# A change to a kernel

A Trainium2 kernel in Tile for eight cores. Each change is traced through the code before it is run; then its result is given, and at the end why.

## The inputs

From the reference program:

~~~python
D_MODEL = 1024
BATCH = 1
SEQ = 256
DEPTH = 2
CHUNK = 64
EPS = 1e-6
N_BRANCHES = 2
D_CONV = D_MODEL
CONV_KERNEL = 31
D_POOL = D_MODEL
POOL_WINDOWS = (2, 4, 8, 16)
N_POOL_GROUPS = len(POOL_WINDOWS)
POOL_GROUP = D_POOL // N_POOL_GROUPS
D_IN = 2 * D_CONV + D_POOL + N_BRANCHES * D_MODEL
N_MOD = 6
PEER_HEADS = 8
PEER_NKEYS = 128
PEER_EXPERTS = PEER_NKEYS * PEER_NKEYS
PEER_DKEY = 256
PEER_DHALF = PEER_DKEY // 2
PEER_TOPK = 16
PEER_BLOCK = 128
kernel_name = "hybrid_gated_conv_pool_peer_encoder"
_drawn_inputs = setup_float32
def setup_float32(seed: int = 0) -> dict:
    key = jax.random.key(0)
    ks = jax.random.split(key, 24)
    f32 = jnp.float32
    L, D = DEPTH, D_MODEL
    nrm = lambda k, shape, s: jax.random.normal(k, shape, f32) * s
    return {
        "x": nrm(ks[0], (BATCH, SEQ, D), 1.0),
        "c": nrm(ks[1], (BATCH, D), 1.0),
        "ada_w": nrm(ks[2], (L, D, N_MOD * D), 0.5 * D ** -0.5),
        "ada_b": nrm(ks[3], (L, N_MOD * D), 0.02),
        "norm1_g": 1.0 + nrm(ks[4], (L, D), 0.05),
        "w_in": nrm(ks[5], (L, D, D_IN), D ** -0.5),
        "b_in": nrm(ks[6], (L, D_IN), 0.02),
        "conv_w": nrm(ks[7], (L, CONV_KERNEL, D_CONV), CONV_KERNEL ** -0.5),
        "conv_b": nrm(ks[8], (L, D_CONV), 0.02),
        "conv_ln_g": 1.0 + nrm(ks[9], (L, D_CONV), 0.05),
        "conv_ln_b": nrm(ks[10], (L, D_CONV), 0.02),
        "w_conv_out": nrm(ks[11], (L, D_CONV, D), D_CONV ** -0.5),
        "pool_w": nrm(ks[12], (L, N_POOL_GROUPS, POOL_GROUP, POOL_GROUP), POOL_GROUP ** -0.5),
        "pool_scale": 0.5 + nrm(ks[13], (L, D_POOL), 0.1),
        "w_out": nrm(ks[14], (L, D, D), D ** -0.5),
        "b_out": nrm(ks[15], (L, D), 0.02),
        "norm2_g": 1.0 + nrm(ks[16], (L, D), 0.05),
        "peer_wq": nrm(ks[17], (L, D, PEER_HEADS * PEER_DKEY), D ** -0.5),
        "peer_keys": nrm(ks[18], (L, PEER_HEADS, 2, PEER_NKEYS, PEER_DHALF), PEER_DHALF ** -0.5),
        "peer_u": nrm(ks[19], (L, PEER_EXPERTS, D), D ** -0.5),
        "peer_v": nrm(ks[20], (L, PEER_EXPERTS, D), 1.0),
        "final_g": 1.0 + nrm(ks[21], (D,), 0.05),
    }
def setup_float32(seed=0):
    import zlib
    import numpy as np
    out = dict(_drawn_inputs(seed))
    spreads = {}
    factors = {'b_in': 3.423, 'conv_b': 2.781, 'conv_ln_b': 3.377}
    for name, (base, spread) in spreads.items():
        noise = np.random.default_rng([zlib.crc32(name.encode()), seed]).standard_normal(out[name].shape)
        drawn = base * np.exp(spread * noise) if base else spread * noise
        out[name] = __import__('jax').numpy.asarray(drawn.astype(out[name].dtype))
    for name, factor in factors.items():
        out[name] = (out[name] * factor).astype(out[name].dtype)
    return out
def setup_inputs():
    return {k: jnp.asarray(v).astype(jnp.bfloat16) for k, v in setup_float32(0).items()}
~~~

## The kernel

This version passes the check below. Parts that the changes do not touch are left out, as marked.

~~~python
import numpy as np
import ml_dtypes
from concourse import mybir
import concourse.bass as bass
BF = mybir.dt.bfloat16
F32 = mybir.dt.float32
H16 = mybir.dt.float16
I32 = mybir.dt.int32
A = mybir.AluOpType
# ... lines 10 to 16 stand in the diff
NCELL = sum((a1 - a0) * nb for a0, a1, nb in CELLS)
def input_shard_spec():
    return {
        "ada_w": (None, None, C8),
        "ada_b": (None, C8),
        "conv_w": (None, None, C8),
# ... lines 23 to 26 left out
        "pool_w": (None, ("core_a", "core_b"), None, "hbm"),
# ... lines 28 to 42 left out
            out[g, t, t] -= 1.0
    return out.astype(ml_dtypes.bfloat16)
def kernel(tc, ins, outs):
    nc = tc.nc
# ... lines 47 to 53 stand in the diff
    iota = np.tile(np.arange(128), (128, 1))
    cmpc = np.zeros((128, 2, 16, 16), np.float32)
    cmpc[:, 0] = np.arange(16) * 16
    cmpc[:, 1] = np.arange(16)
# ... lines 58 to 69 left out
    idb_d = nc.inline_tensor(np.eye(128).astype(ml_dtypes.bfloat16), name="identb")
    from contextlib import ExitStack
    ET = mybir.EngineType
    with ExitStack() as es:
        cp = es.enter_context(tc.sbuf_pool(name="const", bufs=1))
        wp = es.enter_context(tc.sbuf_pool(name="w", bufs=1))
        ip = es.enter_context(tc.sbuf_pool(name="inter", bufs=1))
        pp = es.enter_context(tc.psum_pool(name="ps", bufs=1))
        es.enter_context(tc.manual_schedule(engines={ET.PE, ET.DVE, ET.Activation, ET.Pool, ET.SP}))
        def ps(tag, shape, dt=F32, bufs=2):
# ... lines 80 to 86 stand in the diff
                tot += n
                if tot > limit:
                    tc.add_manual_dep(i.ins, inst.ins.name, SYNC)
                    break
            flight.append((i, nbytes))
            return i
        W = [dict(), dict()]
        done = set()
        KB = 1024
        def load_ada(l):
            t = wp.tile([128, 8, 768], BF, name=f"ada{l}", tag="ada")
            for h in range(3):
                ld(
                    t[:, :, 256 * h : 256 * h + 256],
                    ins["ada_w"][l].rearrange("(k p) q -> p k q", p=128)[:, :, 256 * h : 256 * h + 256],
                    512 * KB,
                )
            W[l]["ada"] = t
        def load_win(l):
# ... lines 106 to 112 stand in the diff
            t = wp.tile([128, 8, 256], BF, name=f"wpp{l}", tag="wn", bufs=2)
            ld(t[:], src[:, :, 2, bass.ds((pid // 2) * 256, 256)], 512 * KB)
            W[l]["wpp"] = t
            t = wp.tile([128, 2, 128], BF, name=f"plw{l}", tag="plw", bufs=1)
            ld(t[:], ins["pool_w"][l, 0].rearrange("(h p) q -> p h q", p=128), 64 * KB)
# ... lines 118 to 124 stand in the diff
            ld(t[:], ins["peer_wq"][l].rearrange("(k p) q -> p k q", p=128), 512 * KB)
            W[l]["wq"] = t
            t = wp.tile([128, 2, 128], BF, name=f"keys{l}", tag="keys", bufs=1)
            ld(t[:], ins["peer_keys"][l, 0].rearrange("s n k -> n s k"), 64 * KB)
            W[l]["keys"] = t
        def load_u(l, i):
            t = wp.tile([128, 1024], BF, name=f"un{l}_{i}", tag="un", bufs=6)
            ld(t[:], ins["peer_u"][l, i * 128 : (i + 1) * 128, :], 256 * KB)
            W[l].setdefault("un", []).append(t)
        def load_v(l, i):
            t = wp.tile([128, 1024], BF, name=f"v{l}_{i}", tag="v", bufs=16)
            ld(t[:], ins["peer_v"][l, i * 128 : (i + 1) * 128, :], 256 * KB)
            W[l].setdefault("v", []).append(t)
        spq = []
        def later(fn, *need):
            spq.append((fn, need))
        def pump():
            while spq and all(n in done for n in spq[0][1]):
# ... lines 143 to 153 stand in the diff
        def rowload(w, name, ap, n, q=None):
            r = used[w]
# ... lines 156 to 195 stand in the diff
        later(lambda: load_sq(1, "wco", "w_conv_out"), "wo0")
        later(lambda: load_sq(1, "wo", "w_out"), "wo0")
        for i in range(16):
            later(lambda i=i: load_u(1, i), f"u0_{i + 10}" if i < 6 else f"u1_{i - 6}")
        for i in range(16):
            later(lambda i=i: load_v(1, i), "v0_1")
        idf = blob_t[:, 0:128].bitcast(F32)
# ... lines 203 to 208 stand in the diff
        class Chan:
            def __init__(self, l):
                R = self.R = {}
                p = "r_"
                if l == 0:
                    R["mg0"] = tile_i([128, 8, 6], F32, "mg0")
                    R["mg1"] = tile_i([128, 8, 6], F32, "mg1")
                    xa = tile_i([128, 2, 8, 128], H16, "xga")
# ... lines 217 to 225 left out
                R["sv"] = tile_i([128, 8, 256], H16, f"svg{l}", "svg")
# ... lines 227 to 245 left out
            def gather(self, n, src, pattern="R p f -> S p R f"):
                inc = self.cc.remote_dma_broadcast_einops(self.aps[n], src, remote_sem=self.sem[n], repeat=pattern)
                self.cc.wait_inc(self.sem[n], inc, acquire=[self.aps[n]])
                return self.aps[n]
            def a2a(self, n, src, pattern):
                inc = self.cc.remote_dma_broadcast_einops(self.aps[n], src, remote_sem=self.sem[n], rearrange=pattern)
                self.cc.wait_inc(self.sem[n], inc, acquire=[self.aps[n]])
                return self.aps[n]
        x0a = tile_i([128, 8, 128], H16, "x0a")
        x0b = tile_i([128, 8, 128], H16, "x0b")
        ch = Chan(0)
        ones = cp.tile([128, 1], BF, name="ones")
        V.memset(ones[:], 1.0 / 1024)
        cols = cp.tile([128, 128], F32, name="cols")
        colb = cp.tile([128, 128], F32, name="colb")
        def col(name, i, n=1):
            w, r = ro[name]
            return (cols if w == "a" else colb)[:, r + i : r + i + n]
        ct_p = ps("sm", [128, 8], BF)
# ... lines 265 to 270 stand in the diff
        V.tensor_mul(cact[:], ctb[:], csg[:])
        rowload("b", "n2", ins["norm2_g"].rearrange("l (k p) -> (l k) p", p=128), 16)
        rowload("b", "lg", ins["conv_ln_g"], 2)
        rowload("b", "lb", ins["conv_ln_b"], 2)
# ... lines 275 to 283 stand in the diff
            for j in js:
                V.tensor_scalar(W[l]["dg"][:, j, :], idb[:], col("cw", 31 * l + j), None, A.mult)
        ec = cp.tile([128, 16], F32, name="ec")
        V.memset(ec[:], float(np.e))
        mhalf = cp.tile([128, 2], F32, name="mhalf")
        V.memset(mhalf[:], -0.5)
        def rms(out, ssum):
            n = ssum.shape[-1]
            V.tensor_scalar(ssum, ssum, 0.0, EPS, A.max, A.add)
            G.tensor_tensor(out, ssum, mhalf[:, 0:n], A.pow)
        def rowbc(out_ps, colap):
            T.matmul(out_ps, colap.broadcast_to([128, 128]), idf, start=True, stop=True)
        def rowbc2(rt, tag="sm"):
            p = ps(tag, [128, 256])
# ... lines 298 to 309 stand in the diff
            else:
                V.tensor_copy(out, in_)
        def mod_send(l):
            ada = W[l]["ada"]
            mp = ps("sm", [128, 6])
            for i in range(6):
                for k in range(8):
                    T.matmul(
                        mp[:, i : i + 1],
                        ada[:, k, i * 128 : (i + 1) * 128],
                        cact[:, k : k + 1],
                        start=(k == 0),
                        stop=(k == 7),
                    )
            ml = tile_i([128, 6], F32, f"ml{l}")
            V.tensor_add(ml[:], mp[:], col("ada_b", 6 * l, 6))
            W[l]["m"] = ch.gather(f"mg{l}", ml[:]).rearrange("p r i -> p (r i)")
            done.add(f"mod{l}")
            pump()
        def mod_first(l):
            d, m = W[l], W[l]["m"]
            d["A1"] = tile_i([128, 8], F32, f"A1_{l}")
            V.scalar_tensor_tensor(d["A1"][:], m[:, 8:16], 1.0, col("n1", 8 * l, 8), A.add, A.mult)
            d["sh1"] = tile_i([128, 8], H16, f"sh1_{l}")
            V.tensor_copy(d["sh1"][:], m[:, 0:8])
        def mod_rest(l):
# ... lines 336 to 341 left out
            for nm, o in (("g1", 16), ("g2", 40)):
# ... lines 343 to 345 left out
                V.tensor_reduce(d[nm][:], tmp[:], axis=X, op=A.add)
            d["gb"] = tile_i([128, 1], F32, f"gb{l}")
            V.tensor_mul(d["gb"][:], d["g1"][:], col("bo", l))
        def bias_z(l, ns=(0, 1, 2, 3)):
            d = W[l]
            bp = ps("sm", [128, 4])
            if "bz" not in d:
                d["bz"] = tile_i([128, 4], F32, f"bz{l}")
            w, o = ro["b_in"]
            for n in ns:
                for k in range(8):
# ... lines 357 to 363 stand in the diff
                T.transpose(tp[:, k * 128 : (k + 1) * 128], src(k), idb[:])
            evac(eng, dst, tp[:])
        def pool_t(l, e0="a", e1="a"):
            d = W[l]
            d["wpt"] = wp.tile([128, 2, 1024], BF, name=f"wpt{l}", tag="wpt", bufs=1)
            for h, e in ((0, e0), (1, e1)):
                tr8(lambda k: d["wpp"][:, k, h * 128 : (h + 1) * 128], e, d["wpt"][:, h, :])
        def pool_w(l):
            d = W[l]
            d["wpool"] = wp.tile([128, 8, 128], H16, name=f"wpoolh{l}", tag="wpool", bufs=1)
            for q in range(2):
                wps = ps("tr", [128, 4, 128])
                for kk in range(4):
                    k = q * 4 + kk
                    for h in range(2):
                        T.matmul(
                            wps[:, kk, :],
                            d["wpt"][:, h, k * 128 : (k + 1) * 128],
                            d["plw"][:, h, :],
                            start=(h == 0),
                            stop=(h == 1),
                        )
                evac("a" if q else "v", d["wpool"][:, q * 4 : q * 4 + 4, :], wps[:])
            done.add(f"pool{l}")
            pump()
        def keys_t(l, e0="a", e1="v"):
            d = W[l]
            d["wqt"] = wp.tile([128, 2, 1024], BF, name=f"wqt{l}", tag="wpt", bufs=1)
            for h, e in ((0, e0), (1, e1)):
                tr8(lambda k: d["wq"][:, k, h * 128 : (h + 1) * 128], e, d["wqt"][:, h, :])
            kp = ps("tr", [128, 256], BF)
            for h in range(2):
# ... lines 396 to 405 stand in the diff
                    for h in range(2):
                        T.matmul(
                            mpp[:, kk, h * 128 : (h + 1) * 128],
                            d["wqt"][:, h, k * 128 : (k + 1) * 128],
                            d["kt"][:, h, :],
                            start=True,
                            stop=True,
                        )
                for kk in range(2):
                    k = 2 * q + kk
                    if kk:
# ... lines 417 to 422 stand in the diff
                    T.matmul(
                        qp[:, h : h + 1],
                        d["wq"][:, k, h * 128 : (h + 1) * 128],
                        d["sh2h"][:, k : k + 1],
                        start=(k == 0),
                        stop=(k == 7),
                    )
            qs = tile_i([128, 2], H16, f"qs{l}", "qs")
            V.tensor_copy(qs[:], qp[:])
            bp = ps("sm", [128, 256])
            for h in range(2):
                T.matmul(
                    bp[:, h * 128 : (h + 1) * 128],
                    qs[:, h : h + 1].broadcast_to([128, 128]),
                    d["kt"][:, h, :],
                    start=True,
# ... lines 439 to 445 stand in the diff
        def U(n, engs="av"):
            for j in range(n):
                l, i = uq_.pop(0)
                t = wp.tile([128, 8, 128], BF, name=f"ut{l}_{i}", tag="ut", bufs=16)
                un = W[l]["un"][i]
                tr8(lambda k: un[:, k * 128 : (k + 1) * 128], engs[j % len(engs)], t[:].rearrange("p k e -> p (k e)"))
                W[l].setdefault("ut", []).append(t)
                done.add(f"u{l}_{i}")
                pump()
        xr = tile_i([128, 256], F32, "xr")
        def sumsq(bs, n):
            sq = tile_i([128, 256], BF, f"sq{n}", "sq", 2)
            st = tile_i([128, 2], F32, f"st{n}", "st", 2)
            sp = ps("sm", [128, 2])
# ... lines 460 to 465 left out
        FILL = {}
        def fill(key):
            for f in FILL.get(key, ()):
                f()
        def scale_x(l, xg, bs):
            d = W[l]
            if "hA" not in d:
                d["hA"] = tile_i([128, 8, 256], H16, f"hA{l}", "hA")
            for k in range(8):
                o = d["hA"][:, k, :].rearrange("p (b t) -> p b t", b=2)
                for b in bs:
                    V.tensor_scalar(o[:, b], xg(b)[:, k, :], d["A1"][:, k : k + 1], None, A.mult)
        def z_mm(l, dst, ns, lo, hi):
            d = W[l]
            for k in range(8):
                for n in ns:
                    T.matmul(dst[n][:, lo:hi], d["win"][:, n, k, :], d["hA"][:, k, lo:hi], start=(k == 0), stop=(k == 7))
        def row_rms(l, rt):
            rb_p = rowbc2(rt)
# ... lines 485 to 511 stand in the diff
            sig(0)
            zev(1)
            V.scalar_tensor_tensor(up[:, 30:286], zz[:, 1, :], d["bz"][:, 1:2], sg[:, 0, :], A.add, A.mult)
            fill((l, "preconv"))
# ... lines 516 to 521 stand in the diff
            sig(3)
            fill((l, "conv"))
            uc = tile_i([128, 256], H16, f"uc{l}", "uc")
            uq = tile_i([128, 256], BF, f"uq{l}", "sq", 2)
            V.tensor_scalar(uc[:], cv[:], col("cb", l), None, A.add)
            S.activation(uq[:], cv[:], F.Square, bias=col("cb", l))
            sp = ps("sm", [128, 4])
            for q, u in enumerate((uc, uq)):
                for b in range(2):
                    T.matmul(sp[:, 2 * q + b : 2 * q + b + 1], u[:, b * 128 : (b + 1) * 128], ones[:], start=True, stop=True)
# ... lines 532 to 552 left out
            sv = tile_i([128, 256], H16, f"svv{l}", "sx", 2)
            V.tensor_mul(sv[:], nf[:], nsg[:])
            svg = ch.gather("sv", sv[:])
            fill((l, "sv"))
            pt = tile_i([128, 2, 128], H16, f"pt{l}", "nsg")
            for b in range(2):
                zq = ps("mm", [128, 128])
                for k in range(8):
                    T.matmul(
                        zq[:], d["hA"][:, k, b * 128 : (b + 1) * 128], d["wpool"][:, k, :], start=(k == 0), stop=(k == 7)
                    )
                S.activation(pt[:, b, :], zq[:], F.Copy, scale=rt[:, b : b + 1])
            fill((l, "sv2"))
            po = ps("mm", [128, 256])
# ... lines 567 to 579 stand in the diff
            xa = tile_i([128, 256], F32, f"xa{l}", "f1", 2)
            V.tensor_scalar(xa[:], xr[:], d["gb"][:], None, A.add)
            fill((l, "y"))
            op = ps("mm", [128, 256])
            for k in range(8):
                T.matmul(op[:], d["wo"][:, k, :], yg[:, k, :], start=(k == 0), stop=(k == 7))
            done.add(f"wo{l}")
            xb = tile_i([128, 256], H16, f"xb{l}", "sx", 2)
            V.scalar_tensor_tensor(xb[:], op[:], d["g1"][:], xa[:], A.mult, A.add)
            d["xgb"] = ch.gather("xgb", xb[:])
            V.scalar_tensor_tensor(xr[:], op[:], d["g1"][:], xa[:], A.mult, A.add)
# ... lines 591 to 605 left out
        def topk_pairs(l, b, t16):
# ... lines 607 to 640 left out
            eq = tile_i([128, 2, 16, 16], BF, f"eq{l}{b}", "zz")
            V.tensor_tensor(
# ... lines 643 to 645 left out
                A.is_equal,
            )
            V.tensor_tensor(eq[:], eq[:], sif[:].unsqueeze(2).broadcast_to([128, 2, 16, 16]), A.mult)
            pl = tile_i([128, 3, 16], F32, f"pl{l}{b}", "pl", 2)
            V.tensor_reduce(
                pl[:, 0:2, :].rearrange("p h k -> p (h k)"), eq[:].rearrange("p h k a -> p (h k) a"), axis=X, op=A.add
            )
            return pl, ex
        def topk_send(l, b, plex):
            pl, ex = plex
            rz = tile_i([128, 1], F32, f"rz{l}{b}", "rz", 2)
            V.tensor_reduce(rz[:], ex[:], axis=X, op=A.add)
# ... lines 658 to 696 stand in the diff
            grv = gr.rearrange("p r (i q) -> p i r q", q=16)
            for c in cs:
                a = act[:, 4 * c : 4 * c + 4, b * 128 : (b + 1) * 128].rearrange("p i (r q) -> p i r q", q=16)
                V.tensor_tensor(a, a, grv[:, 4 * c : 4 * c + 4], A.mult)
        def v_mm(l, act, b, banks, rng):
            for i in rng:
                for n in range(2):
                    T.matmul(
                        banks[n],
                        act[:, i, b * 128 : (b + 1) * 128],
                        W[l]["v"][i][:, n * 512 : (n + 1) * 512],
# ... lines 708 to 717 left out
            xs = ps("sm", [128, 128])
# ... lines 719 to 722 left out
        def peer(l, tail):
            d = W[l]
            xg, sg = d["xgb"], d["sgb"]
            ss = tile_i([128, 2], F32, f"ssb{l}", "ssb")
            V.tensor_reduce(ss[:], sg.rearrange("p r b -> p b r"), axis=X, op=A.add)
            rt = tile_i([128, 2], F32, f"rtb{l}", "rtb")
            rms(rt[:], ss[:])
            def score(b):
                sp = ps("mm", [128, 256])
                for k in range(8):
                    T.matmul(sp[:], xg[:, k, b * 128 : (b + 1) * 128], d["wka"][:, k, :], start=(k == 0), stop=(k == 7))
                t = tile_i([128, 2, 128], F32, f"s{l}{b}", "s", 2)
                return sp, t
            def score_out(b, sp, t):
                V.scalar_tensor_tensor(
                    t[:].rearrange("p h n -> p (h n)"), sp[:], rt[:, b : b + 1], d["bs"][:], A.mult, A.add
                )
                return t
            s0 = score(0)
            rb_p = rowbc2(rt)
            rb = tile_i([128, 256], H16, f"rbb{l}", "rbb")
# ... lines 744 to 749 stand in the diff
                    h2[:, k : k + 2, :], xg[:, k : k + 2, :], rb[:].unsqueeze(1).broadcast_to([128, 2, 256]), A.mult
                )
            for k in range(4, 8):
                G.tensor_tensor(h2[:, k, :], xg[:, k, :], rb[:], A.mult)
            for k in range(8):
                S.activation(
                    h2[:, k, :], h2[:, k, :], F.Identity, scale=d["A2"][:, k : k + 1], bias=d["sh2"][:, k : k + 1]
                )
            s1 = score_out(1, *s1)
            act = tile_i([128, 16, 256], H16, f"act{l}", "act")
            fill((l, "u0"))
            vq = ps("vo", [128, 1024], bufs=1)
            first = [ps("mm", [128, 256])[:], ps("mm", [128, 256])[:], vq[:, 0:256], vq[:, 512:768]]
# ... lines 763 to 765 left out
            for e in range(4):
                S.activation(act[:, e, :], first[e], F.Gelu)
            def u_mm(rng):
                for i in rng:
                    ap = ps("mm", [128, 2, 256])
                    for e in range(2):
                        for k in range(8):
                            T.matmul(ap[:, e, :], d["ut"][2 * i + e][:, k, :], h2[:, k, :], start=(k == 0), stop=(k == 7))
                    S.activation(act[:, 2 * i : 2 * i + 2, :], ap[:], F.Gelu)
            t0 = topk_keys(l, 0, s0)
            p0 = topk_pairs(l, 0, t0)
# ... lines 777 to 794 stand in the diff
            bk0 = [vo[:, 0:512], vo[:, 512:1024]]
            v_mm(l, act, 0, bk0, range(16))
            gate(act, 1, gr1)
            fill((l, "va"))
            or0 = out_send(l, 0, bk0)
            bk1 = [ps("mm", [128, 512])[:], ps("mm", [128, 512])[:]]
            v_mm(l, act, 1, bk1, range(0, 8))
            fill((l, "vb"))
            out_sum(l, 0, or0)
            tail(0)
# ... lines 805 to 846 stand in the diff
        def tail0(b):
            bsl = slice(b * 128, (b + 1) * 128)
            xb = tile_i([128, 128], H16, f"xba{b}", "xba", 2)
            V.tensor_copy(xb[:], xr[:, bsl])
            ch.gather(f"xga{b}", xb[:])
            st = sumsq((b,), f"a{b}")
            st_a[b] = ch.gather(f"sga{b}", st)
            if b == 0:
                scale_x(1, lambda b: xga[:, b], (0,))
        def z_half():
# ... lines 857 to 884 stand in the diff
            V.tensor_scalar(xf[:], xr[:, bsl], col("fg", 0), None, A.mult)
            st = sumsq((b,), f"f{b}")
            tp = ps("sm", [128, 128], BF)
            T.transpose(tp[:], xf[:], idb[:])
# ... lines 889 to 891 left out
            sg = ch.gather(f"sgf{b}", st)
            if b:
                finish(0)
            st_a[b] = (xo, sg)
            if b:
                finish(1)
        def finish(b):
            xo, sg = st_a[b]
            ss = tile_i([128, 1], F32, f"ssf{b}")
            V.tensor_reduce(ss[:], sg.rearrange("p r b -> p b r"), axis=X, op=A.add)
            rt = tile_i([128, 1], F32, f"rtf{b}")
# ... lines 903 to 908 left out
~~~

## The check

Each version is built for the chip and then run in the instruction-level simulator with its race detector on. The run must end, and the outputs must be finite and agree with the reference within bounds. A version can fail by a data race, a semaphore race, a deadlock, NaN or inf, wrong values, a read of memory that it has not written, or a refusal by the build. The simulator fills memory that was never written with NaN and refuses most reads of bytes that still belong to an earlier tile. Tile gives a tile its slot at its first write; tiles of one tag take their slots in the order in which the code first writes them, while other ready work may be reordered; a deadlock over slots is found when the kernel is built. The race detector takes semaphore waits and drains, with what follows from them, as order. Queue order serves between TensorE's matmuls and transposes, except in the row-tile case below; on another engine it does not order a compute instruction's write after an earlier compute instruction's read, whatever the distance. It also counts as data races, when nothing orders them, two engines on one PSUM bank and 32-partition quadrant, reads included; two matmuls from different row tiles of one tiling mode into one bank and quadrant; and two Pool instructions in which different Q7 cores both read or both write the same 16 partitions, the cores being counted from each operand's start partition. A wait on an engine's compute instruction covers its earlier compute instructions. Most reads of SBUF or PSUM bytes last written under another tensor's name are refused, padding included.

## Change 1, to the kernel above

~~~diff
--- before.py
+++ after.py
@@ -10,7 +10,6 @@
 F = mybir.ActivationFunctionType
 X = mybir.AxisListType.X
 RG = [list(range(8))]
-INFLIGHT = 1024 * 1024
 C8 = ("core_a", "core_b", "hbm")
 EPS = 1e-6
 CELLS = ((0, 2, 16), (2, 4, 5), (4, 16, 3))
@@ -47,7 +46,6 @@
     ins = {k: v[tuple(slice(None) for _ in v.shape)] for k, v in ins.items()}
     V, G, S, T = nc.vector, nc.gpsimd, nc.scalar, nc.tensor
     dma = nc.sync.dma_start
-    pid = nc.sync.partition_id()
     band_d = nc.inline_tensor(_bands(), name="bands")
     oh_d = nc.inline_tensor(np.eye(8, dtype=np.float32), name="onehots")
     code = [a * 16 + b for a0, a1, nb in CELLS for a in range(a0, a1) for b in range(nb)]
@@ -80,7 +78,9 @@
             return pp.tile(shape, dt, name=tag, tag=tag, bufs=bufs)
         SYNC = mybir.DependencyInfo(mybir.DependencyClass.Sync, mybir.DependencyReason.SCHED_ONLY)
         flight = []
-        def ld(dst, src, nbytes, limit=INFLIGHT):
+        lim = [2048 * 1024]
+        def ld(dst, src, nbytes):
+            limit = lim[0]
             i = dma(dst, src)
             tot = nbytes
             for inst, n in reversed(flight):
@@ -106,7 +106,9 @@
             t = wp.tile([128, 4, 8, 128], BF, name=f"win{l}", tag="win")
             src = ins["w_in"][l].rearrange("(k p) (j q) -> p k j q", p=128, q=1024)
             for n, j in enumerate((1, 0, 3, 4)):
-                ld(t[:, n], src[:, :, j, bass.ds(pid * 128, 128)], 512 * KB)
+                for h in range(2):
+                    hs = slice(4 * h, 4 * h + 4)
+                    ld(t[:, n, hs], src[:, hs, j, bass.ds(pid * 128, 128)], 256 * KB)
             W[l]["win"] = t
         def load_wpp(l):
             src = ins["w_in"][l].rearrange("(k p) (j q) -> p k j q", p=128, q=1024)
@@ -118,7 +120,9 @@
             W[l]["plw"] = t
         def load_sq(l, nm, key):
             t = wp.tile([128, 8, 128], BF, name=f"{nm}{l}", tag=nm, bufs=1)
-            ld(t[:], ins[key][l].rearrange("(k p) q -> p k q", p=128), 512 * KB)
+            for h in range(2):
+                hs = slice(4 * h, 4 * h + 4)
+                ld(t[:, hs], ins[key][l].rearrange("(k p) q -> p k q", p=128)[:, hs], 256 * KB)
             W[l][nm] = t
         def load_wq(l):
             t = wp.tile([128, 8, 256], BF, name=f"wq{l}", tag="wn", bufs=2)
@@ -143,11 +147,11 @@
                 spq.pop(0)[0]()
         cin = cp.tile([8, 128], BF, name="cin")
         dma(cin[:], ins["c"][0].rearrange("(k p) -> k p", p=128))
-        idb = cp.tile([128, 128], BF, name="idb")
-        S.dma_start(idb[:], idb_d[:])
         ra = cp.tile([128, 128], BF, name="ra")
         rb_ = cp.tile([128, 128], BF, name="rb_")
+        dmy = cp.tile([128, 1], F32, name="dmy")
         V.memset(ra[:], 0.0)
+        V.memset(dmy[:], 0.0)
         V.memset(rb_[:], 0.0)
         ro = {}
         used = {"a": 0, "b": 0}
@@ -156,40 +160,50 @@
             ro.setdefault(name, (w, r))
             (q or S.dma_start)((ra if w == "a" else rb_)[r : r + n, :], ap)
             used[w] = r + n
+        def table(f):
+            S.activation(dmy[:], dmy[:], f)
+        rowload("a", "cw", ins["conv_w"].rearrange("l k c -> (l k) c"), 62)
+        idb = cp.tile([128, 128], BF, name="idb")
+        S.dma_start(idb[:], idb_d[:])
         load_ada(0)
         rowload("a", "ada_b", ins["ada_b"].rearrange("l (i q) -> (l i) q", q=128), 12)
-        rowload("a", "cw", ins["conv_w"].rearrange("l k c -> (l k) c"), 62)
         rowload("a", "n1", ins["norm1_g"].rearrange("l (k p) -> (l k) p", p=128), 16)
         rowload("a", "cb", ins["conv_b"], 2)
-        for l in range(2):
-            rowload(
-                "a", "b_in", ins["b_in"][l].rearrange("(j q) -> j q", q=1024)[:, bass.ds(pid * 128, 128)], 5, q=dma
-            )
-        oh = cp.tile([128, 8], F32, name="oh")
-        xin = cp.tile([128, 2, 128], BF, name="xin")
-        dma(xin[:], ins["x"][0].rearrange("(b p) d -> p b d", p=128)[:, :, bass.ds(pid * 128, 128)])
-        dma(oh[:], oh_d[bass.ds(pid, 1), :].broadcast_to([128, 8]))
+        table(F.Sigmoid)
         xnat = []
         for b in range(2):
             t = wp.tile([128, 1024], BF, name=f"xnat{b}", tag="v", bufs=16)
             ld(t[:], ins["x"][0, b * 128 : (b + 1) * 128, :], 256 * KB)
             xnat.append(t)
+        pid = nc.sync.partition_id()
         load_win(0)
+        for l in range(2):
+            rowload(
+                "b", "b_in", ins["b_in"][l].rearrange("(j q) -> j q", q=1024)[:, bass.ds(pid * 128, 128)], 5, q=dma
+            )
         blob_t = cp.tile([128, blob.shape[1]], I32, name="blob")
         ld(blob_t[:], blob_d[:], 400 * KB)
         load_wpp(0)
-        for i in range(6):
+        oh = cp.tile([128, 8], F32, name="oh")
+        xin = cp.tile([128, 2, 128], BF, name="xin")
+        dma(xin[:], ins["x"][0].rearrange("(b p) d -> p b d", p=128)[:, :, bass.ds(pid * 128, 128)])
+        dma(oh[:], oh_d[bass.ds(pid, 1), :].broadcast_to([128, 8]))
+        load_wq(0)
+        for i in range(4):
             load_u(0, i)
+        lim[0] = 1024 * KB
         band = cp.tile([128, 2, 256], BF, name="band")
         ld(band[:], band_d[bass.ds(pid // 2, 1)].rearrange("o (h p) t -> p (o h) t", p=128), 128 * KB)
         load_sq(0, "wco", "w_conv_out")
+        load_u(0, 4)
+        load_u(0, 5)
         load_sq(0, "wo", "w_out")
-        load_wq(0)
-        later(lambda: load_ada(1), "mod0")
         for i in range(6, 16):
             later(lambda i=i: load_u(0, i), f"u0_{i - 6}")
+        later(lambda: load_ada(1), "mod0")
         for i in range(16):
             later(lambda i=i: load_v(0, i), "mod0")
+        later(lambda: lim.__setitem__(0, 512 * KB))
         later(lambda: load_win(1), "z0")
         later(lambda: load_wpp(1), "pool0")
         later(lambda: load_wq(1), "keys0")
@@ -203,6 +217,7 @@
         iot = blob_t[:, 128:384]
         cmpt = blob_t[:, 384:640].bitcast(BF)
         iob = blob_t[:, 640:704].bitcast(BF)
+        iota8 = cp.tile([128, 128, 8], BF, name="iota8")
         codes = blob_t[:, 704 : 704 + NCELL]
         def tile_i(shape, dt, name, tag=None, bufs=1):
             return ip.tile(shape, dt, name=name, tag=tag or name, bufs=bufs)
@@ -265,6 +280,9 @@
         T.transpose(ct_p[:], cin[:], idb[:8, :8])
         ctb = cp.tile([128, 8], F32, name="ctb")
         V.tensor_copy(ctb[:], ct_p[:])
+        cols_p = ps("sm", [128, 128], BF)
+        T.transpose(cols_p[:], ra[:], idb[:])
+        V.tensor_copy(cols[:], cols_p[:])
         csg = cp.tile([128, 8], F32, name="csg")
         S.activation(csg[:], ctb[:], F.Sigmoid)
         cact = cp.tile([128, 8], H16, name="cact")
@@ -275,9 +293,6 @@
         rowload("b", "psc", ins["pool_scale"], 2)
         rowload("b", "bo", ins["b_out"], 2)
         rowload("b", "fg", ins["final_g"].unsqueeze(0), 1)
-        cols_p = ps("sm", [128, 128], BF)
-        T.transpose(cols_p[:], ra[:], idb[:])
-        V.tensor_copy(cols[:], cols_p[:])
         def diag(l, js):
             if "dg" not in W[l]:
                 W[l]["dg"] = wp.tile([128, 31, 128], BF, name=f"dg{l}", tag="dg", bufs=1)
@@ -298,12 +313,10 @@
             for b in range(2):
                 rowbc(p[:, b * 128 : (b + 1) * 128], rt[:, b : b + 1])
             return p
-        wrm = cp.tile([128, 512], BF, name="wrm")
-        G.memset(wrm[:], 0.0)
         def warm(n):
             t = ps("tr", [128, 512])
             for _ in range(n):
-                T.matmul(t[:], idb[:], wrm[:], start=True, stop=True)
+                T.matmul(t[:], idb[:], cmpt, start=True, stop=True)
         def evac(eng, out, in_):
             if eng == "a":
                 S.activation(out, in_, F.Copy)
@@ -357,7 +370,7 @@
                     T.matmul(bp[:, n : n + 1], d["win"][:, n, k, :], d["sh1"][:, k : k + 1], start=(k == 0), stop=(k == 7))
             for n in ns:
                 c = o + 5 * l + (1, 0, 3, 4)[n]
-                V.tensor_add(d["bz"][:, n : n + 1], bp[:, n : n + 1], cols[:, c : c + 1])
+                V.tensor_add(d["bz"][:, n : n + 1], bp[:, n : n + 1], colb[:, c : c + 1])
         def tr8(src, eng, dst):
             tp = ps("tr", [128, 1024], BF)
             for k in range(8):
@@ -396,10 +409,11 @@
                 T.transpose(kp[:, h * 128 : (h + 1) * 128], d["keys"][:, h, :], idb[:])
             d["kt"] = wp.tile([128, 2, 128], BF, name=f"kt{l}", tag="kt", bufs=1)
             V.tensor_copy(d["kt"][:].rearrange("p h n -> p (h n)"), kp[:])
-        def keys_w(l):
+        def keys_w(l, qs):
             d = W[l]
-            d["wka"] = wp.tile([128, 8, 256], H16, name=f"wka{l}", tag="wka", bufs=1)
-            for q in range(4):
+            if "wka" not in d:
+                d["wka"] = wp.tile([128, 8, 256], H16, name=f"wka{l}", tag="wka", bufs=1)
+            for q in qs:
                 mpp = ps("tr", [128, 2, 256])
                 for kk in range(2):
                     k = 2 * q + kk
@@ -417,6 +431,8 @@
                         V.tensor_scalar(d["wka"][:, k, :], mpp[:, kk], d["A2"][:, k : k + 1], None, A.mult)
                     else:
                         S.activation(d["wka"][:, k, :], mpp[:, kk], F.Copy, scale=d["A2"][:, k : k + 1])
+        def keys_b(l):
+            d = W[l]
             qp = ps("sm", [128, 2])
             for h in range(2):
                 for k in range(8):
@@ -439,7 +455,7 @@
                     stop=True,
                 )
             d["bs"] = tile_i([128, 256], F32, f"bs{l}", "bs")
-            V.tensor_copy(d["bs"][:], bp[:])
+            S.activation(d["bs"][:], bp[:], F.Copy)
             done.add(f"keys{l}")
             pump()
         uq_ = [(l, i) for l in range(2) for i in range(16)]
@@ -485,27 +501,22 @@
             rb = tile_i([128, 256], F32, f"rb{l}", "rb")
             S.activation(rb[:], rb_p[:], F.Copy)
             return rb
-        def mixer(l, rt, zv, zlo, rb):
+        def mixer(l, rt, zv, zlo):
             d = W[l]
             dst = {0: zv[:, 0:256], 1: zv[:, 512:768]}
             z_mm(l, dst, (0, 1), zlo, 256)
             if l == 0:
                 bias_z(0, (0, 1))
-            if rb is None:
-                rb = row_rms(l, rt)
+            rb = row_rms(l, rt)
             dst[2] = ps("mm", [128, 256])
             dst[3] = ps("mm", [128, 256])
             z_mm(l, dst, (2, 3), 0, 256)
-            if l == 0:
-                bias_z(0, (2, 3))
-            done.add(f"z{l}")
-            pump()
             zz = tile_i([128, 4, 256], H16, f"zz{l}", "zz")
-            sg = tile_i([128, 4, 256], H16, f"sgm{l}", "sgm")
+            sg = tile_i([128, 3, 256], H16, f"sgm{l}", "sgm")
             def zev(n):
                 V.tensor_tensor(zz[:, n, :], dst[n], rb[:], A.mult)
             def sig(n):
-                S.activation(sg[:, n, :], zz[:, n, :], F.Sigmoid, bias=d["bz"][:, n : n + 1])
+                S.activation(sg[:, max(n - 1, 0), :], zz[:, n, :], F.Sigmoid, bias=d["bz"][:, n : n + 1])
             up = tile_i([128, 286], H16, f"up{l}", "up")
             G.memset(up[:, 0:30], 0.0)
             zev(0)
@@ -516,6 +527,10 @@
             cv = ps("mm", [128, 256])
             for j in range(31):
                 T.matmul(cv[:], d["dg"][:, j, :], up[:, j : j + 256], start=(j == 0), stop=(j == 30))
+            if l == 0:
+                bias_z(0, (2, 3))
+            done.add(f"z{l}")
+            pump()
             zev(2)
             zev(3)
             sig(2)
@@ -567,13 +582,13 @@
             for b in range(2):
                 T.matmul(po[:], pt[:, b, :], band[:, b, :], start=(b == 0), stop=(b == 1))
             yp = tile_i([128, 256], H16, f"yp{l}", "yp")
-            V.scalar_tensor_tensor(yp[:], po[:], col("psc", l), sg[:, 3, :], A.mult, A.mult)
+            V.scalar_tensor_tensor(yp[:], po[:], col("psc", l), sg[:, 2, :], A.mult, A.mult)
             fill((l, "sv3"))
             cp_ = ps("mm", [128, 256])
             for k in range(8):
                 T.matmul(cp_[:], d["wco"][:, k, :], svg[:, k, :], start=(k == 0), stop=(k == 7))
             y = tile_i([128, 256], H16, f"y{l}", "nf")
-            V.tensor_mul(y[:], cp_[:], sg[:, 2, :])
+            V.tensor_mul(y[:], cp_[:], sg[:, 1, :])
             yb = tile_i([128, 256], H16, f"yb{l}", "sx", 2)
             V.tensor_add(yb[:], y[:], yp[:])
             yg = ch.gather("y", yb[:])
@@ -658,39 +673,36 @@
             V.reciprocal(rz[:], rz[:])
             V.tensor_scalar(pl[:, 2, :], ex[:], rz[:], None, A.mult)
             return ch.a2a(f"pr{b}", pl[:], "R (S q) j k -> S q j R k")
-        def oh_head(l, b, pr, oog):
-            kp = ps("sm", [128, 3, 16])
-            for j in range(3):
-                T.transpose(kp[:, j, :], pr[:, j].rearrange("q r k -> q (r k)"), idf[:16, :16])
-            ksb = tile_i([128, 16], BF, f"ksb{l}{b}", "ksb", 2)
-            V.tensor_copy(ksb[:], kp[:, 1, :])
-            ks = tile_i([128, 3, 16], F32, f"ks{l}{b}", "ks", 2)
-            V.tensor_copy(ks[:], kp[:])
-            kn = tile_i([128, 3, 16], F32, f"kn{l}{b}", "kn", 2)
-            V.tensor_scalar(kn[:], ks[:], -1.0, None, A.mult)
-            V.tensor_tensor(
-                oog[:, 1],
-                iob.unsqueeze(1).broadcast_to([128, 16, 128]),
-                ksb[:].unsqueeze(2).broadcast_to([128, 16, 128]),
-                A.is_equal,
-            )
-            return ks, kn
-        def oh_tail(l, b, kk, oog, nv=10):
-            ks, kn = kk
-            o1 = oog[:, 0]
-            for q in range(16):
-                if q < nv:
-                    V.tensor_scalar(o1[:, q, :], iob, ks[:, 0, q : q + 1], ks[:, 2, q : q + 1], A.is_equal, A.mult)
-                else:
-                    t = tile_i([128, 128], F32, f"sqd{l}{b}{q}", "sqd", 2)
-                    S.activation(t[:], iob, F.Square, bias=kn[:, 0, q : q + 1])
-                    S.activation(o1[:, q, :], t[:], F.Relu, bias=ks[:, 2, q : q + 1], scale=kn[:, 2, q : q + 1])
-        def g_mm(l, b, oog, engs="aaaa"):
-            gs = oog[:, 2].rearrange("p a c -> p (a c)").rearrange("p (i q) -> p i q", q=16)
+        def oh_views(oog):
+            return [oog[:, j].rearrange("p a c -> p (a c)").rearrange("p (n q) -> p n q", q=16) for j in range(3)]
+        def onehots(l, b, pr, oog, js):
+            key = f"ks{b}"
+            if key not in W[l]:
+                kp = ps("sm", [128, 3, 16])
+                for j in range(3):
+                    T.transpose(kp[:, j, :], pr[:, j].rearrange("q r k -> q (r k)"), idf[:16, :16])
+                ks = tile_i([128, 3, 16], H16, f"ks{l}{b}", "ks", 2)
+                V.tensor_copy(ks[:], kp[:])
+                W[l][key] = ks
+            ks = W[l][key]
+            o = oh_views(oog)
+            for j in js:
+                for h in range(2):
+                    hs = slice(8 * h, 8 * h + 8)
+                    V.tensor_tensor(
+                        o[j][:, :, hs],
+                        iota8[:],
+                        ks[:, j, hs].unsqueeze(1).broadcast_to([128, 128, 8]),
+                        A.is_equal,
+                    )
+                if j == 0:
+                    V.tensor_tensor(o[0], o[0], ks[:, 2, :].unsqueeze(1).broadcast_to([128, 128, 16]), A.mult)
+        def g_mm(l, b, oog, engs="avav"):
+            o1, o2, gs = oh_views(oog)
             for w in range(4):
                 gp = ps("tr", [128, 4, 128])
                 for q in range(4):
-                    T.matmul(gp[:, q, :], oog[:, 1, 4 * w + q, :], oog[:, 0, 4 * w + q, :], start=True, stop=True)
+                    T.matmul(gp[:, q, :], o2[:, :, 4 * w + q], o1[:, :, 4 * w + q], start=True, stop=True)
                 evac(engs[w], gs[:, :, 4 * w : 4 * w + 4].rearrange("p i q -> p q i"), gp[:])
             return ch.a2a(f"gr{b}", gs.rearrange("p (s i) q -> p s (i q)", s=8), "R p S f -> S p R f")
         def gate(act, b, gr, cs=range(4)):
@@ -744,6 +756,7 @@
             S.activation(rb[:], rb_p[:], F.Copy)
             s1 = score(1)
             s0 = score_out(0, *s0)
+            table(F.Gelu)
             h2 = tile_i([128, 8, 256], H16, f"h2{l}", "hA")
             for k in (0, 2):
                 V.tensor_tensor(
@@ -777,18 +790,19 @@
             t1 = topk_keys(l, 1, s1)
             pr0 = topk_send(l, 0, p0)
             p1 = topk_pairs(l, 1, t1)
-            u_mm(range(2, 5))
+            for i in (2, 3, 4):
+                fill((l, f"u{i}"))
+                u_mm([i])
             oog = wp.tile([128, 3, 16, 128], H16, name=f"oog{l}", tag="ada")
-            kk0 = oh_head(l, 0, pr0, oog)
+            onehots(l, 0, pr0, oog, (1,))
             pr1 = topk_send(l, 1, p1)
-            u_mm(range(5, 6))
-            oh_tail(l, 0, kk0, oog)
-            u_mm(range(6, 8))
-            fill((l, "u"))
+            onehots(l, 0, pr0, oog, (0,))
+            for i in (5, 6, 7):
+                fill((l, f"u{i}"))
+                u_mm([i])
             gr0 = g_mm(l, 0, oog)
-            kk1 = oh_head(l, 1, pr1, oog)
-            oh_tail(l, 1, kk1, oog)
             fill((l, "g"))
+            onehots(l, 1, pr1, oog, (1, 0))
             gr1 = g_mm(l, 1, oog)
             gate(act, 0, gr0)
             vo = ps("vo", [128, 1024], bufs=1)
@@ -805,42 +819,44 @@
             v_mm(l, act, 1, bk1, range(8, 16))
             done.add(f"v{l}_1")
             pump()
+            table(F.Sigmoid)
             or1 = out_send(l, 1, bk1)
             fill((l, "or"))
             out_sum(l, 1, or1)
             tail(1)
-        x_p = ps("tr", [128, 256], BF)
+        diag(0, range(14))
+        mod_send(0)
+        ssx = tile_i([128, 2], F32, "ssx")
+        sqx = tile_i([128, 1024], BF, "sqx", "zz")
         for b in range(2):
-            T.transpose(x_p[:, b * 128 : (b + 1) * 128], xin[:, b, :], idb[:])
-        warm(8)
-        mod_send(0)
-        V.tensor_copy(xr[:], x_p[:])
-        ssx = tile_i([128, 2], F32, "ssx")
-        sqx = tile_i([128, 1024], BF, "sqx", "sgm")
-        for b in range(2):
-            tr8(lambda k: xnat[b][:, k * 128 : (k + 1) * 128], "v", (x0a, x0b)[b][:].rearrange("p k t -> p (k t)"))
+            tr8(lambda k: xnat[b][:, k * 128 : (k + 1) * 128], "va"[b], (x0a, x0b)[b][:].rearrange("p k t -> p (k t)"))
             S.activation(sqx[:], xnat[b][:], F.Square, scale=1.0 / 32, accum_out=ssx[:, b : b + 1])
+        rt0 = tile_i([128, 2], F32, "rt0")
+        diag(0, range(14, 24))
+        mod_first(0)
+        scale_x(0, lambda b: (x0a, x0b)[b][:], (0, 1))
+        rms(rt0[:], ssx[:])
         cb_p = ps("sm", [128, 128], BF)
         T.transpose(cb_p[:], rb_[:], idb[:])
         V.tensor_copy(colb[:], cb_p[:])
-        rt0 = tile_i([128, 2], F32, "rt0")
-        rms(rt0[:], ssx[:])
-        rb0 = row_rms(0, rt0)
-        diag(0, range(16))
-        warm(8)
-        mod_first(0)
-        scale_x(0, lambda b: (x0a, x0b)[b][:], (0, 1))
-        FILL[(0, "preconv")] = [lambda: diag(0, range(16, 31)), lambda: U(1, "a")]
+        G.tensor_copy(iota8[:], iob.unsqueeze(2).broadcast_to([128, 128, 8]))
+        def residual():
+            x_p = ps("tr", [128, 256], BF)
+            for b in range(2):
+                T.transpose(x_p[:, b * 128 : (b + 1) * 128], xin[:, b, :], idb[:])
+            V.tensor_copy(xr[:], x_p[:])
+        FILL[(0, "preconv")] = [lambda: diag(0, range(24, 31))]
         FILL[(0, "conv")] = [lambda: mod_rest(0)]
-        FILL[(0, "ln")] = [lambda: U(1, "a"), lambda: pool_t(0, "a", "v"), lambda: warm(2)]
-        FILL[(0, "sv")] = [lambda: pool_w(0)]
-        FILL[(0, "sv2")] = [lambda: U(1)]
-        FILL[(0, "sv3")] = [lambda: U(1, "v")]
-        FILL[(0, "y")] = [lambda: keys_t(0), lambda: U(1), lambda: keys_w(0)]
-        FILL[(0, "xb")] = [lambda: mod_send(1), lambda: U(4)]
+        FILL[(0, "ln")] = [lambda: pool_t(0, "a", "v"), lambda: keys_t(0, "a", "a")]
+        FILL[(0, "sv")] = [lambda: pool_w(0), residual]
+        FILL[(0, "sv2")] = [lambda: U(1, "v")]
+        FILL[(0, "sv3")] = [lambda: keys_w(0, (0,)), lambda: U(1, "a")]
+        FILL[(0, "y")] = [lambda: keys_w(0, (1, 2, 3)), lambda: U(1), lambda: keys_b(0)]
+        FILL[(0, "xb")] = [lambda: U(3)]
         zv = ps("vo", [128, 1024], bufs=1)
-        mixer(0, rt0[:], zv, 0, rb0)
-        U(7)
+        mixer(0, rt0, zv, 0)
+        for i in (2, 3, 4, 5, 6):
+            FILL[(0, f"u{i}")] = [lambda: U(2, "a")]
         rta = tile_i([128, 2], F32, "rta")
         st_a = {}
         zn = {}
@@ -857,28 +873,29 @@
             zn["zv"] = ps("vo", [128, 1024], bufs=1)
             z_mm(1, {0: zn["zv"][:, 0:256], 1: zn["zv"][:, 512:768]}, (0, 1), 0, 128)
         xga = ch.xga
-        FILL[(0, "g")] = [lambda: U(4, "a")]
+        FILL[(0, "u4")].append(lambda: mod_send(1))
+        FILL[(0, "g")] = [lambda: U(3, "a")]
         FILL[(0, "va")] = [lambda: diag(1, range(16))]
         FILL[(0, "vb")] = [lambda: mod_first(1), lambda: mod_rest(1), lambda: diag(1, range(16, 31))]
-        FILL[(0, "or")] = [z_half, lambda: bias_z(1), lambda: pool_t(1, "a", "a"), lambda: pool_w(1)]
+        FILL[(0, "or")] = [z_half, lambda: bias_z(1), lambda: pool_t(1, "a", "a")]
         peer(0, tail0)
         ch.close()
         ch = Chan(1)
-        warm(3)
+        pool_w(1)
+        ssa = tile_i([128, 2], F32, "ssa")
         scale_x(1, lambda b: xga[:, b], (1,))
-        ssa = tile_i([128, 2], F32, "ssa")
         for b in range(2):
             V.tensor_reduce(ssa[:, b : b + 1], st_a[b].rearrange("p r b -> p b r"), axis=X, op=A.add)
         rms(rta[:], ssa[:])
-        FILL[(1, "preconv")] = [lambda: U(1, "a")]
-        FILL[(1, "ln")] = [lambda: U(2, "a"), lambda: warm(3)]
+        FILL[(1, "ln")] = [lambda: U(1, "a"), lambda: keys_t(1, "a", "v")]
         FILL[(1, "sv")] = [lambda: U(1)]
         FILL[(1, "sv2")] = [lambda: U(1)]
-        FILL[(1, "sv3")] = [lambda: U(1, "v"), lambda: warm(2)]
-        FILL[(1, "y")] = [lambda: keys_t(1), lambda: U(1), lambda: keys_w(1)]
-        FILL[(1, "xb")] = [lambda: U(4)]
-        mixer(1, rta[:], zn["zv"], 128, None)
-        U(1)
+        FILL[(1, "sv3")] = [lambda: keys_w(1, (0,)), lambda: U(1, "a")]
+        FILL[(1, "y")] = [lambda: keys_w(1, (1, 2, 3)), lambda: U(1, "a"), lambda: keys_b(1)]
+        FILL[(1, "xb")] = [lambda: U(2)]
+        mixer(1, rta, zn["zv"], 128)
+        for i in (2, 3, 4):
+            FILL[(1, f"u{i}")] = [lambda: U(2, "a")]
         def tail1(b):
             bsl = slice(b * 128, (b + 1) * 128)
             xf = tile_i([128, 128], BF, f"xf{b}", "xf", 2)
~~~

### Trace

1. The diff in order, without judgement.
 - `INFLIGHT` goes. `ld` reads `lim[0]`, at 2048 KB, then 1024 KB, then 512 KB.
 - `pid` is formed later. `load_win` and `load_sq` split into half loads.
 - Tile `dmy` [128,1] and `table(f)` are new. The `rowload` order changes, with `cw` first and `b_in` moved to rows of `rb_`. `load_wq(0)` comes earlier, and `load_ada(1)` is queued behind the `load_u` entries.
 - `iota8` [128,128,8] BF is new. `cols` is made earlier. `wrm` goes and `warm` reads `cmpt`.
 - `bias_z` reads `colb`. `keys_w` takes `qs`, `keys_b` is split off, and `bs` is copied on the Scalar engine.
 - `mixer` loses `rb`, `sg` shrinks to three planes, and `bias_z(0,(2,3))` moves behind the convolution.
 - `oh_head` and `oh_tail` become `onehots` over `oog` in [n,q] order, which `g_mm` reads with a step of 16.
 - The `peer` fills are divided into `u2` to `u7`. `sqx` moves to tag `zz`.
 - The FILL tables are rewritten. Notably `keys_t(0, "a", "a")` moves to `(0,"ln")`, while `pool_w(0)` stays at `(0,"sv")`.

2. Row columns. Does any reader of `cols` or `colb` come before its bytes? Rows of `ra` are 62+12+16+2 = 92, within 128, all row loads traced before the transpose into `cols`. Rows of `rb_` are 10+16+2+2+2+2+1 = 35. `b_in` starts at row 0, and `bias_z` adds `o + 5*l + (1,0,3,4)[n]`, at most 0+5+4 = 9, read from `colb`. The `colb` copy is traced before `mixer(0, ...)`, where `bias_z(0, (0,1))` first runs. This closes.

3. `dmy` and `pid`. `V.memset(dmy[:], 0.0)` precedes `table(F.Sigmoid)`, and 0 is harmless to Sigmoid and Gelu in place. `pid` is assigned before `load_win(0)`, `b_in`, `load_wpp(0)`, `xin` and `band`. Nothing called above it among the printed lines uses it.

4. `sg` planes. `max(n-1,0)` maps 0→0, 2→1, 3→2. Readers use `sg[:,0]`, `sg[:,1]` for the conv gate and `sg[:,2]` for the pool gate. The indices agree.

5. Load queue. Does the queue order leave `W[1]["ada"]` absent when `mod_send(1)` is traced? `load_u(0,15)` needs `u0_9`. Layer 0 makes 1+1+1+3 = 6 U tiles in the mixer, 8 after `u2` and 10 after `u3`. At that point `pump` issues `load_u(0,15)`, then `load_ada(1)`. `mod_send(1)` is at `u4`, so it finds the tile. U totals: 6+10 = 16 for layer 0, and for layer 1 3+1+1+1+1+1+2+6 = 16. `u_mm([2])` reads tiles 4 and 5, already made, and each later one reads 2i, 2i+1 after its fill. This closes.

6. `onehots`. `ks` is H16 holding integers below 128 and the gate weight. `iota8` is written by Pool from `iob` and read by Vector. Pool has no PSUM operand there. `o[j][:, :, hs]` is [128,128,8], the same shape as `iota8[:]` and as the broadcast. `g_mm` transposes the roles consistently: `o2[:, :, c]` stationary and `o1[:, :, c]` moving, both [128,128]. `gs` is view 2 of `oog`, disjoint from 0 and 1.

7. Tag `wpt`. `pool_t` allocates `wpt0` by `tag="wpt", bufs=1`; `keys_t` allocates `wqt0` by `name=f"wqt{l}", tag="wpt", bufs=1`. One slot serves both. Who still reads `wpt0` when `wqt0` is first written? `pool_w` does, through `d["wpt"][:, h, k * 128 : (k + 1) * 128]` as stationary operand. The old tables ran `pool_t` at `ln`, `pool_w` at `sv`, `keys_t` at `y`, which frees the slot first. The new ones run
 - `(0,"ln")`: `pool_t(0,"a","v")`, `keys_t(0,"a","a")`
 - `(0,"sv")`: `pool_w(0)`, `residual`.
 The call to `fill((l,"ln"))` is in omitted lines. It must precede `fill((l,"sv"))`, because otherwise `d["wpt"]` would not have existed for `pool_w` in the passing version.

8. Could `pool_w` nevertheless be executed first? All five engines are under `manual_schedule`, so PE keeps code order; the PSUM slots give a second, independent answer. Tag `tr` has `bufs=2`. Allocations in order:
 - P0, P1: the two `tr8` of `pool_t`, in slots 0 and 1, evacuated to `wpt0` by Scalar and Vector.
 - K0, K1: the two `tr8` of `keys_t`, in slots 0 and 1 after P0 and P1 are evacuated.
 - K2: `kp`, which needs K0 released.
 - W0, W1: `wps` of `pool_w`, which come after K2.
 K0 is released when Scalar evacuates it into `wqt0[:, 0, :]`. That copy is the first write of `wqt0`, and needs the slot of `wpt0`. That slot is free only after the last `pool_w` matmul, which writes W1. W0 and W1 are first written after K2. K2 waits for K0.
 The ring is: evacuation of K0 → release of `wpt0` → matmuls into W0/W1 → first write of K2 → evacuation of K0. No instruction in it can start.

9. Could another size or tag open the ring? `wpp` and `wq` are in tag `wn` with two slots, unrelated. `keys_t` carries no change of tag in its context lines, and a second `wpt` buffer appears nowhere in the diff. Layer 1 differs: `pool_t(1)` is at `(0,"or")`, `pool_w(1)` runs right after `Chan(1)`, and `keys_t(1)` at `(1,"ln")` follows, so its slot is free. Only layer 0 is caught.

10. Space. `iota8` adds 128·8·2 = 2048 B. `wrm` returns 1024 B and `sgm` 512 B, with `dmy` small and the printed `ksb`, `kn` and `sqd` gone too. There is no growth. `sqx` in `zz` is 2048 B, the size of `zz0`, and its only use ends before `zz0` is written.

11. Weighing. The printed lines leave rows, views, U counts and queue keys consistent. The slot cycle of step 8 depends on no timing and arises on every schedule, and slots are resolved while the kernel is built. The forecast is a deadlock found at build, on `wqt0` waiting for `wpt0`.

Verdict before the run: it deadlocks (chance of passing: 3 in 100).

### Result

The version deadlocked.

~~~text
concourse.bass_interp.DeadlockException: Deadlock detected!
Tile un0_6_643 (needed by I-644, InstDMACopy from kernel.py::84) is waiting for a slot of tag 'un' of pool 'w' (bufs=6); all of that tag's slots are held by un0_0_158, un0_1_160, un0_2_162, un0_3_164, un0_4_171, un0_5_173.
Tile mm_431 (needed by I-432, InstMatmult from kernel.py::529) is waiting for a slot of tag 'mm' (without tag= or offset=, a tile's tag is its name) of pool 'ps' (bufs=2); all of that tag's slots are held by mm_398, mm_399.
If the tiles on a line above must be live at the same time, raise bufs= for their tag or give some of them another tag.
Core 0, ins I-433, InstMatmult from kernel.py::529 deadlocked waiting for instruction I-432, InstMatmult from kernel.py::529 to start in instruction I-433
Core 0, ins I-434, InstMatmult from kernel.py::529 deadlocked waiting for instruction I-433, InstMatmult from kernel.py::529 to start in instruction I-434
Core 0, ins I-442, InstMatmult from kernel.py::529 deadlocked waiting for instruction I-441, InstMatmult from kernels/tile_own_2
~~~

## Trying a fix

I-432 at line 529, the first convolution matmul, needs an 'mm' slot for mm_431 (cv); mm_398 and mm_399 are dst[2] and dst[3], freed by zev(2) and zev(3). The change put bias_z(0, (2, 3)) between: its Vector add precedes zev(2), yet waits for bias matmuls behind the convolution on TensorE. That closes a ring. un0_6_643 (I-644, line 84) only waits for later transposes of un0_0_158; I-433, I-434 and I-442 are followers, and the message is cut there. One repair puts zev(2) and zev(3) ahead of that add. Moving bias_z behind them keeps it after the convolution and before sig(2). Step 8's hidden ring is the same slip: keys_t(0) must follow pool_w(0), whose matmuls free tag wpt, so it moves to the "sv" fill.

~~~diff
--- before.py
+++ after.py
@@ -528,10 +528,10 @@
             for j in range(31):
                 T.matmul(cv[:], d["dg"][:, j, :], up[:, j : j + 256], start=(j == 0), stop=(j == 30))
+            zev(2)
+            zev(3)
             if l == 0:
                 bias_z(0, (2, 3))
             done.add(f"z{l}")
             pump()
-            zev(2)
-            zev(3)
             sig(2)
             sig(3)
@@ -848,6 +848,6 @@
         FILL[(0, "preconv")] = [lambda: diag(0, range(24, 31))]
         FILL[(0, "conv")] = [lambda: mod_rest(0)]
-        FILL[(0, "ln")] = [lambda: pool_t(0, "a", "v"), lambda: keys_t(0, "a", "a")]
-        FILL[(0, "sv")] = [lambda: pool_w(0), residual]
+        FILL[(0, "ln")] = [lambda: pool_t(0, "a", "v")]
+        FILL[(0, "sv")] = [lambda: pool_w(0), lambda: keys_t(0, "a", "a"), residual]
         FILL[(0, "sv2")] = [lambda: U(1, "v")]
         FILL[(0, "sv3")] = [lambda: keys_w(0, (0,)), lambda: U(1, "a")]
~~~

Both evacuations now depend only on finished z matmuls and earlier Vector work, so cv gets its slot; the bias still reaches bz before sig(2). With pool_w(0) first, the first write of wqt0 waits only for earlier matmuls, and kt is ready before keys_w at "sv3". No tile or byte is added, and the U counts stay 16 and 16. The remaining risk is a further fault of the large change, such as a race or another slot ring in left-out lines, hidden until now. Chance of passing: 80 in 100.

The patched version passed the check.

The run confirms that the two hunks together remove the deadlock; neither was tested alone, nor was the patched version run on a chip. The first hunk opens the reported ring: on Vector, `zev(2)` and `zev(3)` no longer stand behind an add that waits for matmuls after the convolution. The second hunk gives up the `keys_t(0)` fill at `ln`. Putting `bias_z(0, (2, 3))` back before `cv` would open the reported ring too, in place of the first hunk; this was not run. "depend only on finished z matmuls and earlier Vector work" leaves out that `zev` also reads `rb`, written by `S.activation(rb[:], rb_p[:], F.Copy)`; `zev(0)`, earlier on Vector, already waits for it, so this adds no ring.

## Why change 1 failed

The rule follows from `bufs=2` and `manual_schedule`: a third tile of a tag may be due while both slots are held, as long as the release of the slot it takes can be reached without its own first write or a later instruction of the queue that makes that write. Before the change `bias_z(0, (2, 3))` ran ahead of the convolution, so nothing on Vector between `cv` and `zev(2)` needed a later matmul. `keys_t(0)` stood at `y`, after `pool_w(0)`.

On a chip. The build stops while the instructions are being ordered, so no program exists and nothing reaches a chip.

The trace in hindsight. The outcome was reached by a wrong cause. Step 11 ends "on `wqt0` waiting for `wpt0`"; the message names no `wpt` tile. Step 1 listed the moved `bias_z(0,(2,3))`, but no later step traced its Vector adds against `cv` and `zev(2)`.

The ring of steps 7 and 8 is a likely second deadlock, later in code order. It was not run alone. The patched version lacks it, since `keys_t(0, "a", "a")` stands in the `sv` fill after `pool_w(0)`.

Step 7 placed the `ln` fill, whose call is in left-out lines, by inference. The patched version keeps the lines of steps 2 to 6 and 10 and passes the check.

To carry over. When engines keep code order and a block with work on two of them is moved between a tile's first write and the accesses that free its tag's slots, follow both queues and check that the freeing access does not stand behind an instruction that waits for work queued after that first write.
